# Transformer layer: gated rotary attention with top-4 mixture of experts

A Trainium2 kernel in Tile, and a series of changes to it. Each change is traced through the code, then its result is given.

The kernel first runs attention, spatial gating, normalisation and routing over 512 tokens, then takes the 32 experts in the steps of `PLAN`, each with an up projection, a gated activation and a down projection. Expert weights stream over the sync queue into rings of `raw` tiles in the order of `todo`, while the tensor engine accumulates in three two-bank `acc` slots of PSUM and uses two `misc` slots for transposes. Follow-up work is written as generators: `swiglu` and `outputs` wait in queues, preparation and scatter wait in `side`, and `pump`, `flush` or `drain` emits them between matmuls. Tile supplies semaphores and slots, and `in_order` keeps each engine's instructions in the order in which the code traces them. A conditional tail computes the tokens that exceed the slots given to an expert.

## The inputs

The reference program's inputs, by name, type and shape:

~~~text
x: float32 [1, 512, 1024]
positions: int32 [1, 512]
ln_in_g: float32 [1024]
ln_in_b: float32 [1024]
w_in: float32 [1, 1024, 1792]
b_in: float32 [1, 1792]
sinks: float32 [1, 8]
gn_g: float32 [1, 64]
gn_b: float32 [1, 64]
w_s: float32 [1, 8, 128, 128]
b_s: float32 [1, 8, 128]
w_out: float32 [1, 1024, 1024]
b_out: float32 [1, 1024]
ln1_g: float32 [1, 1024]
ln1_b: float32 [1, 1024]
w_router: float32 [1, 1024, 32]
b_router: float32 [1, 32]
w_gate_up: float32 [1, 32, 1024, 2048]
b_gate_up: float32 [1, 32, 2048]
w_down: float32 [1, 32, 1024, 1024]
b_down: float32 [1, 32, 1024]
ln2_g: float32 [1, 1024]
ln2_b: float32 [1, 1024]
~~~

## The kernel

This version passes the check below. Parts that the changes do not touch are left out, as marked.

~~~python
import math
from contextlib import ExitStack, contextmanager
import numpy as np
import concourse.bass as bass
import concourse.tile as tile
from concourse import mybir
from concourse._compat import with_exitstack
from concourse.masks import make_identity
F32 = mybir.dt.float32
F32R = mybir.dt.float32r
BF = mybir.dt.bfloat16
F16 = mybir.dt.float16
I32 = mybir.dt.int32
U32 = mybir.dt.uint32
U8 = mybir.dt.uint8
AF = mybir.ActivationFunctionType
OP = mybir.AluOpType
AX = mybir.AxisListType
PSUM = bass.MemoryType.PSUM
P = 128
D = 1024
S = 512
T = S // P
KT = D // P
HD = 64
NQ = 8
NKV = 2
E = 32
TOPK = 4
EPS = 1e-5
ALPHA = 2.0 ** 0.25
SEED = 1597463007.0 - 4194304.0
MAGIC = 12582912.0
NEG = -1e30
NRING_A = 3
NRING_B = 5
NRING_C = 2
FETCH = 8
XTB = 5
HTB = 4
NSPLIT = 6
NSPLIT_M = 4
NEAR = 3
FILL1 = [1, 4, 2, 3, 3, 3, 4, 1, 6]
FILL2 = [6, 4, 4, 6, 10, 3, 3, 6, 2]
GN = [4, 4, 4, 5]
GNM = [1, 0, 0, 0]
RES = [0, 2, 2, 5, 8]
LOOK = 4
AHEAD = 2
GRAB = [9, 6, 3, 3]
WARM = [6, 8]
INV_FREQ = [float(v) for v in np.float32(500000.0) ** (-np.arange(0, 16, 2, dtype=np.float32) / np.float32(16))]
def _bits(v, n):
    m, e = math.frexp(v)
    return math.ldexp(round(math.ldexp(m, n)), e - n)
# ... lines 57 to 66 left out
PIF = 3.1415925
PLAN = "N XX SS SS L SS L SS L SS L SS L SS L SS L SS L SS N"
@with_exitstack
def kernel_body(ctx: ExitStack, tc: tile.TileContext, x, pos, gb_in, w_in, b_in, sinks,
                      gn_g, gn_b, w_sT, b_sT, w_out, b_out, ln1_g, ln1_b, w_router, b_router,
                      w_gu, b_gu, w_dn, b_dn, ln2_g, ln2_b, out, plan=PLAN):
    nc = tc.nc
    def rows(ap, n):
        return bass.AP(tensor=ap.tensor, offset=ap.offset, ap=[[0, P], [1, n]])
    const = ctx.enter_context(tc.tile_pool(name="const", bufs=1))
    ring = ctx.enter_context(tc.tile_pool(name="ring", bufs=NRING_A, reuse_waits="tile"))
    dram = ctx.enter_context(tc.tile_pool(name="dram", bufs=1, space=bass.MemoryType.DRAM))
    h1d = dram.tile([S, D], F32, name="h1d")
    keep = ctx.enter_context(tc.tile_pool(name="keep", bufs=1))
    late = ExitStack()
    psp = ExitStack()
    ps = [psp.enter_context(tc.tile_pool(name="psp", bufs=1, space=PSUM))]
    def ps_pair(tag):
        return ps[0].tile([P, 2, 512], F32, name=tag)
    def ps_one():
        return ps[0].tile([P, 512], F32, name="accA", bufs=T)
    def ps_acc():
        return ps[0].tile([P, 2, 512], F32, name="acc", bufs=3)
    def ps_m():
        return ps[0].tile([P, 512], F32, name="misc", bufs=2)
    rings = [(ring, NRING_A)]
    turn = [0]
    def ring_tile(shape):
        if len(rings) == 1:
            return ring.tile(shape, F32, name="raw")
        i = turn[0]
        turn[0] = (i + 1) % sum(n for _, n in rings)
        for pool, n in rings:
            if i < n:
                return pool.tile(shape, F32, name="raw")
            i -= n
    def load_w(src):
        raw = ring_tile([P, 4, 512])
        nc.sync.dma_start(out=raw, in_=src)
        return raw
    last = {}
    @contextmanager
    def in_order():
# ... lines 110 to 112 left out
        for i in traced[n:]:
            if i.engine in last:
                tc.add_manual_dep(i, last[i.engine].name, mybir.DependencyInfo(
                    mybir.DependencyClass.NoSync, mybir.DependencyReason.DATA), reason="in_order")
            last[i.engine] = i
    def split_half(src, eng=None):
        hi = split.tile([P, 2, 512], F32R, name="hi")
        lo = split.tile([P, 2, 512], F32R, name="lo")
        nc.scalar.copy(out=hi, in_=src)
        (eng or nc.vector).tensor_sub(lo, src, hi)
        return hi, lo
    class Stream:
        def __init__(self):
            self.raw, self.parts, self.taken, self.done = [], {}, 0, 0
        def add(self, raw):
            self.raw.append(raw)
        def ahead(self, eng=None):
            raw = self.raw[self.done // 2]
            self.parts[self.done] = split_half(raw[:, 2 * (self.done % 2):2 * (self.done % 2) + 2], eng)
            self.done += 1
        def take(self, look=LOOK, eng=None):
            q = self.taken
            self.taken += 1
            while self.done <= q + look and self.done < 2 * len(self.raw):
                self.ahead(eng)
            return self.parts.pop(q)
    stream = Stream()
    def neg_rsqrt(pool, dst, src, shape, scale, tag, vec=None):
        w = pool.tile([P, 3] + shape, F32, name=tag, bufs=2)
# ... lines 142 to 155 left out
    def finish(pool, mv, n):
        rb = pool.tile([P, 2, n], F32, name="rb%d" % n, bufs=2)
        neg_rsqrt(pool, rb[:, 0], mv[:, :, 1], [n], 1.0, "nr%d" % n)
        nc.vector.tensor_mul(rb[:, 1], mv[:, :, 0], rb[:, 0])
        nc.vector.tensor_scalar(rb[:, 0], rb[:, 0], -1.0, None, op0=OP.mult)
        return rb[:, 0], rb[:, 1]
    words = plan.split()
    nx, nl, ns = 2 * words.count("XX"), words.count("L") + words.count("N"), 2 * words.count("SS")
    assert words[0] == words[-1] == "N" and nx + nl + ns == E
    nxt = {"X": 1, "L": 1 + nx, "S": nx + nl}
    steps = []
    for i, w in enumerate(words):
        n = len(w)
        kind = "L" if w == "N" else w[0]
        if i:
            steps.append((w, list(range(nxt[kind], nxt[kind] + n))))
            nxt[kind] += n
        else:
            steps.append((w, [0]))
    def halved(i):
        return steps[i][0] == "L"
    def units(i):
        w, rs = steps[i]
        if w == "XX":
            return [(rs[0], 0, False), (rs[1], 0, False), (rs[0], P, True)]
        return [(rs[0], 0, w == "SS")]
    def parts(i, u):
        if u[2]:
            return [(0, slice(0, 64)), (1, slice(64, P))]
        return [(steps[i][1].index(u[0]), slice(0, P))]
    order = keep.tile([1, E], I32, name="order")
    guw = w_gu.rearrange("o e (k p) n -> o e k p n", p=P)
    guv = w_gu.rearrange("o e (k q p) (g c j) -> o e k q p c g j", p=P, q=2, g=2, c=2)
    dnv = w_dn.rearrange("o e (k p q) d -> o e k p (q d)", p=P, q=2)
    regs = {}
    def expert(i, m):
        r = steps[i][1][m]
        if i == 0:
            return 0
        if r not in regs:
            regs[r] = nc.sync.value_load(order[0:1, r:r + 1], min_val=0, max_val=E - 1)
        return regs[r]
    weights = []
    class Weights:
        def __init__(self, i, raw):
            self.raw, self.left, self.parts = raw, 2 * halved(i), []
    unused = [0]
    def split_ahead(n):
        for w in weights[:NEAR]:
            while w.left and unused[0] < n:
                split_next(w)
    def split_next(w):
# ... lines 208 to 210 left out
        hi, lo = (msplit.tile([P, 2, 512], F32R, name=a) for a in ("hi", "lo"))
        nc.scalar.copy(out=hi, in_=w.raw[:, 2 * h:2 * h + 2])
        nc.vector.tensor_sub(lo, w.raw[:, 2 * h:2 * h + 2], hi)
        w.parts.append((hi, lo))
    def fetch(i, m, j):
        e = expert(i, m)
        raw = ring_tile([P, 4, 512])
        sel = e if i == 0 else bass.ds(e, 1)
        if j < 8 and steps[i][0] != "XX":
            src = guw[0, e, j] if i == 0 else guw[0, sel, j].rearrange("o p n -> p (o n)")
            nc.sync.dma_start(out=raw.rearrange("p a b -> p (a b)"), in_=src)
        elif j < 8:
            c, k = divmod(j, 4)
            for q in range(2):
                nc.sync.dma_start(out=raw[:, 2 * q:2 * q + 2],
                                  in_=guv[0, sel, k, q, :, c].rearrange("o p g j -> p (o g) j"))
        else:
            src = dnv[0, e, j - 8] if i == 0 else dnv[0, sel, j - 8].rearrange("o p n -> p (o n)")
            nc.sync.dma_start(out=raw.rearrange("p a b -> p (a b)"), in_=src)
        weights.append(Weights(i, raw))
    def fetch_cols(i, m, c):
        raw = ring_tile([P, 4, 512])
        for j in range(2):
            src = dnv[0, bass.ds(expert(i, m), 1), 2 + j].rearrange("o p (q d) -> p (o q) d", q=2)
            nc.sync.dma_start(out=raw[:, 2 * j:2 * j + 2], in_=src[:, :, c * 512:(c + 1) * 512])
        weights.append(Weights(i, raw))
    NS = len(steps)
    seq = [(0, "U"), (0, "D0"), (0, "D1")]
    for i in range(1, NS):
        down = [(i - 1, "D0"), (i - 1, "D1")] if i > 1 and steps[i - 1][0] != "XX" else []
        if steps[i][0] == "XX":
            seq += down + [(i, "A"), (i, "B"), (i, "D0"), (i, "D1")]
        else:
            seq += [(i, "U")] + down
    seq += [(NS - 1, "D0"), (NS - 1, "D1")]
    span = {"U": range(0, 8), "A": range(0, 4), "B": range(4, 8), "D0": range(8, 10), "D1": range(10, 12)}
    todo = [(i, m, j) for i, ph in seq for j in span[ph] for m in range(len(steps[i][1]))]
    def fetch_next():
        if todo:
            i, m, j = todo.pop(0)
            if i < NS - 1 or j < 10:
                fetch(i, m, j)
            else:
                fetch_cols(i, m, j - 10)
    def pick(ap, k):
        a = (k // 2) * 2 * P + k % 2
        return ap[:, a:a + 2 * P - 1:2]
    ident = const.tile([P, P], F32)
    make_identity(nc, ident)
    hn = keep.tile([P, T, D], F32, name="hn")
    with ExitStack() as pc:
        def rpool(stack, name, bufs):
            return stack.enter_context(tc.tile_pool(name=name, bufs=bufs, side="right", reuse_waits="tile"))
# ... lines 264 to 268 left out
        identr = pin.tile([P, P], F32R, name="identr")
# ... lines 270 to 274 left out
        gbt = pst.tile([16, P], F32, name="gbt")
        post = pst.tile([P, T], I32, name="post")
        nc.sync.dma_start(out=hn[:, 0], in_=xs[:, 0])
        nc.scalar.dma_start(out=gbt, in_=gb_in)
        nc.scalar.dma_start(out=post, in_=pos)
        raws = [load_w(win[:, 0:4, 0:512])]
        nc.sync.dma_start(out=hn[:, 1], in_=xs[:, 1])
        raws.append(load_w(win[:, 4:8, 0:512]))
        for t in (2, 3):
            nc.sync.dma_start(out=hn[:, t], in_=xs[:, t])
        ones = pst.tile([P, P], F32, name="ones")
        nc.gpsimd.memset(ones, 1.0)
        mlow = pin.tile([P, P], F32, name="mlow")
        nc.gpsimd.affine_select(out=mlow, in_=ones, pattern=[[1, P]], compare_op=OP.is_ge, fill=0.0,
                                base=0, channel_multiplier=-1)
        mup = pin.tile([P, P], F32, name="mup")
        nc.gpsimd.affine_select(out=mup, in_=ones, pattern=[[-1, P]], compare_op=OP.is_gt, fill=0.0,
                                base=0, channel_multiplier=1)
        msel = pin.tile([P, P], U8, name="msel")
        tril = pin.tile([P, P], F32, name="tril")
# ... lines 295 to 297 left out
        inv = pst.tile([P, 8], F32, name="inv")
        for i in range(8):
            nc.gpsimd.memset(inv[:, i:i + 1], INV_FREQ[i])
        raw_kv = ring.tile([P, 4, 512], F32, name="raw")
# ... lines 302 to 304 left out
        bin_t = pin.tile([P, 768], F32, name="bin")
        nc.sync.dma_start(out=bin_t, in_=rows(b_in, 768))
        bg_raw = pst.tile([33, D], F32, name="bgr")
# ... lines 308 to 311 left out
        sink_t = pin.tile([P, NQ], F32, name="sink")
        bst = pin.tile([P, NQ], F32, name="bst")
        gng = pin.tile([P, HD], F32, name="gng")
        gnb = pin.tile([P, HD], F32, name="gnb")
        wst = pin.tile([P, NQ, P], F32, name="wst")
# ... lines 317 to 320 left out
        bo = pin.tile([P, D], F32, name="bo")
# ... lines 322 to 333 left out
        gb = pst.tile([P, 2, KT], F32, name="gb")
        nc.vector.tensor_copy(gb.rearrange("p a k -> p (a k)"), gbp[:, 0:16])
        tT = pw.tile([P, 2, KT, S], F32R, name="tT")
        def split_T(src_p, k):
            nc.scalar.copy(out=tT[:, 0, k], in_=src_p)
            nc.vector.tensor_sub(tT[:, 1, k], src_p, tT[:, 0, k])
        def three(o, t, k, hi, lo, first, last):
            a = tT[:, 0, k, t * P:(t + 1) * P]
            b = tT[:, 1, k, t * P:(t + 1) * P]
            nc.tensor.matmul(o, lhsT=a, rhs=hi, start=first, stop=False)
            nc.tensor.matmul(o, lhsT=a, rhs=lo, start=False, stop=False)
            nc.tensor.matmul(o, lhsT=b, rhs=hi, start=False, stop=last)
        st = {}
        def bn(t, j):
            if t not in st:
                st[t] = wk.tile([P, 2, 6], F32, name="st%d" % t, bufs=1)
            nc.vector.bn_stats(st[t][:, j], hn[:, t, j * 512:(j + 1) * 512])
        def norm_in(ts):
            mv = wk.tile([P, len(ts), 2], F32, name="mv%d" % len(ts))
# ... lines 353 to 357 left out
        def turn_in(ts, q, eng):
# ... lines 359 to 362 left out
            hf = pst.tile([P, kn, n * P], F32, name="hf%d" % n, bufs=2)
# ... lines 364 to 380 left out
        def query(t, q):
            hi, lo = wq[q]
            for j in range(2):
                k = 2 * q + j
                three(accq[t], t, k, hi[:, j], lo[:, j], k == 0, k == KT - 1)
        def keyval(t, q):
            hi, lo = (w.rearrange("p a b -> p (a b)").rearrange("p (k n) -> p k n", n=256) for w in wkv[q])
            for j in range(4):
                k = 4 * q + j
                three(akv[:, t], t, k, hi[:, j], lo[:, j], k == 0, k == KT - 1)
        NA = T * 8
        trm = pin.tile([P, 3, NA], F32, name="trm")
        def rotary():
            posf = pst.tile([P, T], F32, name="posf")
            nc.gpsimd.tensor_copy(posf, post)
            ang = pst.tile([P, T, 8], F32, name="ang")
# ... lines 397 to 399 left out
            mq = pst.tile([P, 4, NA], F32, name="mq")
            v = nc.gpsimd
            pr = pst.tile([P, 3, NA], F32, name="pr")
            def mul_add(a, n, c):
                p = pr if len(a.shape) == 3 else pr[:, 0]
                v.tensor_scalar(p, n, c, None, op0=OP.mult)
                v.tensor_add(a, a, p)
            def rnd(dst, src, scale):
                v.tensor_scalar(dst, src, scale, MAGIC, op0=OP.mult, op1=OP.add)
                v.tensor_scalar(dst, dst, -MAGIC, None, op0=OP.add)
# ... lines 410 to 417 left out
            nred = pst.tile([P, 3, NA], F32, name="nred")
            def reduce(a, n):
                rnd(n, a, 1.0 / PI2)
                for cc in (C1, C2, C3):
                    mul_add(a, n, -cc)
# ... lines 423 to 435 left out
        with in_order():
# ... lines 437 to 476 left out
            sc = pin.tile([P, 2, T, 8], F32, name="sc")
# ... lines 478 to 482 left out
            bg = pin.tile([33, D], F32R, name="bg")
            nc.scalar.copy(out=bg, in_=bg_raw)
            nc.vector.tensor_sub(bg[32:33], bg_raw[32:33], bg[32:33])
            oner = pin.tile([33, P], F32R, name="oner")
# ... lines 487 to 490 left out
        qk = pin.tile([P, T, 640], F32, name="qk")
        vt = pin.tile([P, T, 128], F32, name="vt")
        gu = pin.tile([P, T, 512], F32, name="gu")
        gv = pin.tile([P, T, 512], F32, name="gv")
        gvh = gv.rearrange("p t (h d) -> p t h d", d=HD)
        kT = att.tile([P, NKV, 2, S], F32R, name="kT")
        def rope(t0, c0, nh):
# ... lines 498 to 500 left out
            r = pin.tile([P, 4] + sh[1:], F32, name="rp%d" % nh)
# ... lines 502 to 508 left out
        def bias_q(t):
            nc.vector.tensor_add(qk[:, t, 0:512], accq[t], bin_t[:, 0:512])
        def bias_kv(t):
            nc.vector.tensor_add(qk[:, t, 512:640], akv[:, t, 0:128], bin_t[:, 512:640])
            nc.vector.tensor_add(vt[:, t], akv[:, t, 128:256], bin_t[:, 640:768])
# ... lines 514 to 556 left out
        def out_half(t, k, parts=None):
            hi, lo = (parts or first[1])[k % 4 // 2]
            three(first[0][t], t, k, hi[:, k % 2], lo[:, k % 2], k == 0, k == KT - 1)
        fill = gating()
        def run(n):
            for _ in range(n):
                next(fill, None)
        H, hT_ = {}, {}
        def heads(n):
            kh = att.tile([P, NKV, 2, 2, HD], F32R, name="kh")
# ... lines 567 to 570 left out
            qh = att.tile([P, NQ, 2, HD], F32R, name="qh")
# ... lines 572 to 583 left out
        def turn_q(n, g):
# ... lines 585 to 588 left out
            qT = att.tile([P, 4, P], F32R, name="qT", bufs=2)
            nc.scalar.copy(out=qT, in_=pt.rearrange("p (h q) -> p h q", h=4))
            hT_[n, g] = qT
        A = {}
        empty = [att.tile([P, 4, P], F32, name="sb", bufs=2) for _ in range(2)]
        for sb in empty:
            nc.gpsimd.memset(sb, NEG)
        def scores(n, g):
# ... lines 597 to 602 left out
            if n:
                sb = att.tile([P, 4, P], F32, name="sb", bufs=2)
# ... lines 605 to 608 left out
        def largest(n, g):
            sp, sb = A[n, g]
            nc.vector.copy_predicated(sb, msel[:, None, :].to_broadcast([P, 4, P]), sp[:, :, P:256])
            sm = att.tile([P, 5, 4], F32, name="sm", bufs=2)
# ... lines 613 to 624 left out
        def turn_p(n, g):
# ... lines 626 to 630 left out
            pcur = att.tile([P, 4, P], F32, name="pcur", bufs=2)
            nc.vector.tensor_mul(pcur, ptv, mlow[:, None, :].to_broadcast([P, 4, P]))
            pprv = None
            if n:
                pprv = att.tile([P, 4, P], F32, name="pprv", bufs=2)
# ... lines 636 to 649 left out
        def weighted(n, g):
            po, sm = A.pop((n, g))
            nc.vector.tensor_tensor(qk[:, n, g * 256:(g + 1) * 256].rearrange("p (h d) -> p h d", d=HD),
                                    po[:, 0:256].rearrange("p (h d) -> p h d", d=HD),
                                    sm[:, 4, :, None].to_broadcast([P, 4, HD]), op=OP.mult)
        def gate_norm():
            gm = pin.tile([P, 2, T, NQ], F32, name="gm")
# ... lines 657 to 770 left out
        rt = ctx.enter_context(tc.tile_pool(name="rt", bufs=1, reuse_waits="tile"))
        ring_b = late.enter_context(tc.tile_pool(name="ringb", bufs=NRING_B, reuse_waits="tile"))
        rings.insert(0, (ring_b, NRING_B))
        wk2 = rpool(pc, "wk2", 2)
        l1 = [wk2.tile([P, D], F32, name="bc") for _ in range(2)]
# ... lines 776 to 778 left out
        wr = wk2.tile([P, KT, E], F32, name="wr", bufs=1)
        nc.sync.dma_start(out=wr, in_=w_router.rearrange("o (k p) e -> p (o k) e", p=P))
        lb = wk2.tile([KT, P], F32, name="lb", bufs=1)
        nc.sync.dma_start(out=lb, in_=ln1_b.rearrange("o (k p) -> (o k) p", p=P))
        brt = wk2.tile([P, E], F32, name="brt", bufs=1)
        nc.sync.dma_start(out=brt, in_=rows(b_router, E))
        wrh = wk2.tile([P, KT, 2, E], F32R, name="wrh", bufs=1)
# ... lines 786 to 788 left out
        def iota(tile_ap, n, base=0, cm=0):
            nc.gpsimd.iota(tile_ap, pattern=[[1, n]], base=base, channel_multiplier=cm,
                           allow_small_or_imprecise_dtypes=True)
        prow = rt.tile([P, 1], F32, name="prow")
        iota(prow, 1, cm=1)
        ie = rt.tile([P, E], F32, name="ie")
        iota(ie, E)
        slot1 = rt.tile([P, 2 * P], F16, name="slot1")
        nc.gpsimd.memset(slot1[:, 192:256], -1.0)
        iota(slot1[:, 0:192], 192, base=1)
        itok = rt.tile([P, S], F16, name="itok")
        iota(itok, S)
        oneb = rt.tile([P, P], BF, name="oneb")
        nc.gpsimd.memset(oneb, 1.0)
        before = rt.tile([P, P], BF, name="before")
        nc.gpsimd.affine_select(out=before, in_=oneb, pattern=[[1, P]], compare_op=OP.is_gt, fill=0.0,
                                base=0, channel_multiplier=-1)
        onec = rt.tile([P, 1], F32, name="onec")
        nc.gpsimd.memset(onec, 1.0)
        oner1 = wk2.tile([1, P], F32, name="oner1", bufs=1)
        nc.gpsimd.memset(oner1, 1.0)
        base = rt.tile([P, E], F32, name="base")
        nc.vector.tensor_scalar(base, ie, -1.0, float(E - 1), op0=OP.mult, op1=OP.add)
        nc.vector.memset(base[:, 0:1], 1.0e6)
        tmpc = rt.tile([P, 4], F32, name="tmpc")
# ... lines 814 to 820 left out
        onee = wk2.tile([P, E], F32, name="onee", bufs=1)
        nc.gpsimd.memset(onee, 1.0)
        hit = wk2.tile([P, 1], F32, name="hit", bufs=1)
        hitb = wk2.tile([P, 1], BF, name="hitb", bufs=1)
        zro = wk2.tile([P, E], F32, name="zro", bufs=1)
        nc.gpsimd.memset(zro, 0.0)
        aux = rt.tile([P, T, E, 4], F32R, name="aux")
        aux0 = rt.tile([P, T, 2], F32, name="aux0")
        pm3 = rt.tile([P, 3, E], F32R, name="pm3")
# ... lines 830 to 834 left out
        two = wk2.tile([2 * E, E], F32, name="two", bufs=1)
        for j in range(2):
            nc.gpsimd.tensor_copy(two[j * E:(j + 1) * E], ident[j * E:(j + 1) * E, j * E:(j + 1) * E])
        bt = rt.tile([P, D], F32R, name="bt")
        braw = wk2.tile([P, D], F32, name="gm", bufs=2)
# ... lines 840 to 843 left out
        G = keep.tile([P, T, E], F32, name="G")
        M2 = rt.tile([P, T, E], BF, name="M2")
        def router_bias():
            pt = ps_m()
            nc.tensor.transpose(pt[:, 0:KT], lb, ident[0:KT, 0:KT])
            lbT = wk2.tile([P, KT], F32, name="lbT", bufs=1)
# ... lines 850 to 854 left out
            row = wk2.tile([1, E], F32, name="row", bufs=1)
# ... lines 856 to 861 left out
        Q, L = {}, {}
        def second(t, ks):
            if t not in L:
                L[t] = ps_one() if t else ps_pair("accD")[:, 0]
            for k in ks:
                hi, lo = sp2[2 + k // 2]
                three(L[t], t, k, hi[:, k % 2], lo[:, k % 2], k == 0, k == KT - 1)
        def add(t, c):
            if t not in Q:
                Q[t] = wk2.tile([P, 4], F32, name="q1")
# ... lines 872 to 874 left out
        def center(t):
            q = Q[t]
            nc.vector.tensor_scalar(q[:, 2:3], q[:, 0:1], q[:, 1:2], -1.0 / D, op0=OP.add, op1=OP.mult)
            hT = L[t, "h"] = wk2.tile([P, KT, 2, P], F32R, name="hT", bufs=1)
            nc.scalar.activation(hT.rearrange("p k a q -> p (k a q)")[:, 0:D], hn[:, t], AF.Square, bias=q[:, 2:3], scale=1.0, accum_out=q[:, 3:4])
            gm = L[t, "g"] = wk2.tile([P, D], F32, name="gm", bufs=2)
# ... lines 881 to 883 left out
        def newton(t):
            r = Q[t][:, 3:4]
            neg_rsqrt(wk, r, r, [1], 1.0 / D, "nr1", nc.gpsimd)
# ... lines 887 to 897 left out
        def logits(t):
# ... lines 899 to 902 left out
            lt = wk.tile([2 * E, 2 * P], F32, name="lt")
            nc.scalar.copy(out=lt, in_=pl[0:2 * E, 0:2 * P])
            L[t, "t"] = lt
        def gather_logits(t):
            lt = L[t, "t"]
            pl = L[t, "l"] = ps_m()
            for j in range(2):
                nc.tensor.matmul(pl[:, 0:E], lhsT=lt[:, j * P:(j + 1) * P], rhs=two, start=j == 0, stop=j == 1)
# ... lines 911 to 919 left out
        def store(t):
            nc.scalar.dma_start(out=h1d[t * P:(t + 1) * P, :], in_=hn[:, t])
        def route(t):
            lg = wk.tile([P, E], F32, name="lg")
            nc.vector.scalar_tensor_tensor(lg, L[t, "l"][:, 0:E], Q[t][:, 3:4], brt, op0=OP.mult, op1=OP.add)
            L[t, "lg"] = lg
        def first_hit(t):
            lg = L[t, "lg"]
            above = wk.tile([P, E], F32, name="above")
# ... lines 929 to 936 left out
        def pick4(t):
            lg = L[t, "lg"]
            m8 = wk.tile([P, 8], F32, name="m8")
            i8 = wk.tile([P, 8], U32, name="i8")
            tk = rt.tile([P, 4, 4], F32, name="tk", bufs=2)
# ... lines 942 to 947 left out
            eq = rt.tile([P, 4, E], F32, name="eq", bufs=2)
# ... lines 949 to 968 left out
        def place_own(t):
            nc.tensor.matmul(pp[0][:, t * E:(t + 1) * E], lhsT=before, rhs=M2[:, t], start=t == 0, stop=True)
        oh0 = rt.tile([P, T, P], F32, name="oh")
        v0 = rt.tile([P, T], F32, name="v0")
        xp = []
        def place0(t):
            nc.vector.scalar_tensor_tensor(v0[:, t:t + 1], pp[0][:, t * E:t * E + 1], 1.0, M2[:, t, 0:1],
                                           op0=OP.add, op1=OP.mult)
            nc.vector.tensor_scalar(oh0[:, t], slot1[:, 0:P], v0[:, t:t + 1], None, op0=OP.is_equal)
        def warm(n):
            o = ps_one() if n else None
            for _ in range(n):
                nc.tensor.matmul(o, lhsT=oneb, rhs=oneb[:, None, :].to_broadcast([P, 4, P]), start=True, stop=True)
        def grab(t, k):
            if not xp:
                xp.extend([ps_one(), ps_one()])
            nc.tensor.matmul(xp[k // 4][:, k % 4 * P:(k % 4 + 1) * P], lhsT=hn[:, t, k * P:(k + 1) * P], rhs=oh0[:, t],
                             start=t == 0 and k % 4 == 0, stop=t == T - 1 and k % 4 == 3)
        grabbed = [(t, k) for t in range(T) for k in range(KT)]
        def grabs(n):
            for _ in range(n):
                grab(*grabbed.pop(0))
# ... lines 991 to 993 left out
        with in_order():
            for t in range(T):
# ... lines 996 to 1014 left out
                if t == 0:
                    next(rb)
                if t:
                    gather_logits(t - 1)
# ... lines 1019 to 1023 left out
                if t == 0:
                    next(rb)
                second(t, range(7, 8))
                add(t, 1)
# ... lines 1028 to 1050 left out
            first_hit(t)
            grabs(len(grabbed))
            pick4(t)
    mw = late.enter_context(tc.tile_pool(name="mw", bufs=2, reuse_waits="tile"))
    moe = late.enter_context(tc.tile_pool(name="moe", bufs=1, reuse_waits="tile"))
    XT, XG, SL, YH = {}, {}, {}, {}
    u0 = (0, 0, False)
    tab = mw.tile([P, T, 4, E], F32R, name="hT", bufs=HTB)
    tabf = tab.bitcast(F32)
    vpos = moe.tile([P, T, E], F32, name="vpos")
    perm = moe.tile([P, E], F32, name="perm")
    over = keep.tile([1, E + 1], I32, name="over")
    god = dram.tile([P, T, E], F32, name="god")
    msplit = late.enter_context(tc.tile_pool(name="msplit", bufs=NSPLIT_M, reuse_waits="tile"))
    if NRING_C:
        rings.append((late.enter_context(tc.tile_pool(name="ringc", bufs=NRING_C, reuse_waits="tile")), NRING_C))
# ... lines 1067 to 1069 left out
    def routing():
        M4 = mw.tile([P, T, 4, E], BF, name="sh", bufs=1)
# ... lines 1072 to 1079 left out
        cc = moe.tile([P, 2], F32, name="cc")
        nc.vector.tensor_copy(cc[:, 0:1], pc_[:, 0:1])
        nc.vector.scalar_tensor_tensor(cc[:, 1:2], cc[:, 0:1], float(E), tmpc[:, 2:3], op0=OP.mult, op1=OP.add)
        rowk = mw.tile([P, E], F32, name="capr", bufs=1)
# ... lines 1084 to 1093 left out
        warm(WARM[1])
    groups = [u for i in range(NS) for u in units(i)]
    step_of = {u: i for i in range(NS) for u in units(i)}
    def prep_t(u):
        both = u != u0 and halved(step_of[u])
        xT = [mw.tile([P, KT, P], F32R if both else F32, name="xT", bufs=XTB) for _ in range(1 + both)]
        XT[u] = xT
        xg = None if u == u0 else XG.pop(u)
        for c in range(2):
# ... lines 1103 to 1113 left out
            yield
    def drain(g):
        for _ in g:
            pass
# ... lines 1118 to 1132 left out
    ps[0] = ctx.enter_context(tc.tile_pool(name="ps", bufs=1, space=PSUM, reuse_waits="tile"))
    ps_m()
    trt = mw.tile([P, S], F32R, name="sh", bufs=1)
    def tables():
# ... lines 1137 to 1150 left out
        capr = mw.tile([P, E], F32, name="capr", bufs=1)
# ... lines 1152 to 1155 left out
        gover = mw.tile([P, T, E], F32, name="hT", bufs=HTB)
        nc.vector.tensor_tensor(gover, vpos, capr[:, None, :].to_broadcast([P, T, E]), op=OP.is_gt)
        ovs = mw.tile([P, E], F32, name="capr2", bufs=1)
# ... lines 1159 to 1162 left out
        ovt = mw.tile([1, 1], F32, name="ovt", bufs=1)
        nc.vector.reduce_sum(ovt, pg[0:1, 0:E], axis=AX.X)
        nc.vector.tensor_copy(over[:, E:E + 1], ovt)
        gsum = rt.tile([P, T, E], F32, name="oh")
# ... lines 1167 to 1170 left out
    def residual():
        braw = mw.tile([3 * E, D], F32, name="sg")
        for j in range(3):
            nc.sync.dma_start(out=braw[j * E:(j + 1) * E], in_=b_dn[0])
        bdn = mw.tile([3 * E, D], F32R, name="y")
# ... lines 1176 to 1185 left out
    def prep(u):
        r, off, pair = u
        oh = rt.tile([P, T, P], F32R, name="oh")
# ... lines 1189 to 1200 left out
        sl = mw.tile([P, 4], F32, name="sl", bufs=6 + AHEAD)
        idx = mw.tile([P, 1], I32, name="idx", bufs=AHEAD + 1)
# ... lines 1203 to 1208 left out
        xg = mw.tile([P, D], F32, name="xg", bufs=AHEAD)
# ... lines 1210 to 1213 left out
    def scatter(u):
        sh = mw.tile([P, S], F32R, name="sh", bufs=1)
# ... lines 1216 to 1227 left out
    urgent, later = [], []
    def pump(n=1):
        for _ in range(n):
            clock[0] += 1
            for q in (urgent, later):
                while q and next(q[0], q) is q:
                    q.pop(0)
                if q:
                    break
            else:
                pump_side()
    def pump_side():
        for ent in list(side):
            if ent[1] <= clock[0]:
                try:
                    ent[1] = clock[0] + (next(ent[0]) or 0)
                    return
                except StopIteration:
                    side.remove(ent)
    def flush(*queues):
        for q in queues or (urgent, later):
            while q:
                drain(q.pop(0))
    def drain_all():
        while side:
            drain(side.pop(0)[0])
    def chain(gs):
        for g in gs:
            yield from g
    def products(i, u, outs, lhs, q, ws, first, last):
        if halved(i):
            hi, lo = ws[0].parts[q]
            for g in range(2):
                nc.tensor.matmul(outs[g], lhsT=lhs[0], rhs=hi[:, g], start=first, stop=False)
                nc.tensor.matmul(outs[g], lhsT=lhs[0], rhs=lo[:, g], start=False, stop=False)
            for g in range(2):
                nc.tensor.matmul(outs[g], lhsT=lhs[1], rhs=hi[:, g], start=False, stop=last)
        else:
            for g in range(2):
                for m, cs in parts(i, u):
                    nc.tensor.matmul(outs[g][cs], lhsT=lhs[0][:, cs], rhs=ws[m].raw[:, 2 * q + g], start=first, stop=last)
    def slots0():
# ... lines 1270 to 1272 left out
        SL[u0] = mw.tile([P, 4], F32, name="sl", bufs=6 + AHEAD)
        nc.vector.tensor_copy(SL[u0][:, 0:2], pa0[:, 0:2])
        yield
    side += [[slots0(), 2], [tables(), 0], [residual(), 0]]
    state = {}
    def begin(i):
        us = units(i)
        sels = []
        for r, off, pair in us:
            sel = mw.tile([P, P], F32R, name="sel", bufs=4)
            if pair:
                for q in range(2):
                    nc.vector.tensor_copy(sel[:, q * 64:q * 64 + 64], perm[:, r + q:r + q + 1].to_broadcast([P, 64]))
            else:
                nc.vector.tensor_copy(sel, perm[:, r:r + 1].to_broadcast([P, P]))
            sels.append(sel)
        state[i] = dict(us=us, sels=sels, pend=[], hT={}, dn=None)
    def load_group(u):
        n = groups.index(u)
        if u not in XG:
            yield from prep(u)
            yield 6
        yield from prep_t(u)
        for v in groups[n + 1:n + 1 + AHEAD]:
            if v not in SL:
                yield from prep(v)
    def plan_prep(i):
        if i + 1 < NS:
            side.insert(2 if i == 0 else 0, [chain([load_group(u) for u in units(i + 1)]), 0])
    def swiglu(i, u, acc, c):
        st = state[i]
        if len(st["pend"]) > 1:
            turn_act(i)
        g = mw.tile([P, 2, 512], F32, name="sg")
        nc.vector.tensor_scalar(g[:, 0], acc[:, 0], 7.0, None, op0=OP.min)
        nc.scalar.activation(g[:, 0], g[:, 0], AF.Gelu_apprx_sigmoid)
        yield
        nc.vector.tensor_scalar(g[:, 1], acc[:, 1], 7.0, -7.0, op0=OP.min, op1=OP.max)
        nc.vector.scalar_tensor_tensor(g[:, 1], g[:, 1], 1.0, g[:, 0], op0=OP.add, op1=OP.mult)
        def tr():
            pt = ps_m()
            for j in range(4):
                nc.tensor.transpose(pt[:, j * P:(j + 1) * P], pick(g[:, 1], j), ident)
            both = halved(i)
            hT = st["hT"][u, c] = [mw.tile([P, 4, P], F32R if both else F32, name="hT", bufs=HTB) for _ in range(1 + both)]
            pv = pt.rearrange("p (k s) -> p k s", k=4)
            nc.scalar.copy(out=hT[0], in_=pv)
            if both:
                nc.vector.tensor_sub(hT[1], pv, hT[0])
        st["pend"].append(tr)
        yield
    def take(i):
        ws = []
        for _ in steps[i][1]:
            fetch_next()
            ws.append(weights.pop(0))
        return ws
    def ready(i, ws, q):
        if halved(i):
            if len(ws[0].parts) <= q:
                split_next(ws[0])
            unused[0] -= 1
        room = NSPLIT_M - halved(i)
        while ws[0].left and unused[0] < room:
            split_next(ws[0])
        split_ahead(room)
    def bias(sel, a, c):
        for g in range(2):
            nc.tensor.matmul(a[:, g], lhsT=sel[g * E2:(g + 1) * E2],
                             rhs=bt[g * E2:(g + 1) * E2, c * 512:(c + 1) * 512], start=True, stop=False)
    def turn_act(i):
        st = state.get(i)
        if st and st["pend"]:
            st["pend"].pop(0)()
            return True
    def phase_up(i):
        st = state[i]
        u = st["us"][0]
        flush(urgent)
        accs = [ps_acc(), ps_acc()]
        for c in range(2):
            bias(st["sels"][0], accs[c], c)
        for k in range(KT):
            ws = take(i)
            for h in range(2):
                ready(i, ws, h)
                products(i, u, [accs[0][:, h], accs[1][:, h]], [x[:, k] for x in XT[u]], h, ws, False, k == KT - 1)
            if not (k > 1 and turn_act(i - 1)):
                pump(1 if halved(i) else 2)
        urgent.extend(swiglu(i, u, accs[c], c) for c in range(2))
    def phase_half(i, c):
        st = state[i]
        flush()
        accs = [ps_acc() for _ in st["us"]]
        for a, sel in zip(accs, st["sels"]):
            bias(sel, a, c)
        for k in range(KT):
            if k % 2 == 0:
                ws = take(i)
            ready(i, ws, k % 2)
            for u, a in zip(st["us"], accs):
                products(i, u, [a[:, 0], a[:, 1]], [x[:, k] for x in XT[u]], k % 2, ws, False, k == KT - 1)
            if not (c and k > 3 and turn_act(i)):
                pump(2)
        urgent.extend(swiglu(i, u, a, c) for u, a in zip(st["us"], accs))
    def phase_down(i, half):
        st = state[i]
        if half == 0:
            flush()
        while (half or len(st["hT"]) < len(st["us"]) or steps[i][0] != "XX") and turn_act(i):
            pass
        if half == 0:
            st["dn"] = [ps_acc() for _ in st["us"]]
            if i == NS - 1:
                st["dn"].append(ps_acc())
        for k in range(half * 4, half * 4 + 4):
            if k % 2 == 0:
                ws = take(i)
            ready(i, ws, k % 2)
            for u, a in zip(st["us"], st["dn"]):
                b = st["dn"][1] if i == NS - 1 else a
                products(i, u, [a[:, 0], b[:, 1]], [h[:, k % 4] for h in st["hT"][u, k // 4]], k % 2, ws, k == 0, k == KT - 1)
            if not (half and k > 4 and direct(i + 1) and turn_act(i + 1)):
                if halved(i):
                    pump()
                elif k % 2:
                    pump(2)
    def direct(i):
        return i < NS and (i == NS - 1 or steps[i + 1][0] == "XX") and steps[i][0] != "XX"
    scat = []
    def settle(left=0):
        while len(scat) > left:
            ent = scat.pop(0)
            if ent in side:
                side.remove(ent)
                drain(ent[0])
    def output(u, a, y, c):
        gcol = SL[u][:, 1:2]
        nc.scalar.activation(y[:, 0, c], a, AF.Copy, scale=gcol)
        yield
        nc.vector.scalar_tensor_tensor(y[:, 1, c], a, gcol, y[:, 0, c], op0=OP.mult, op1=OP.subtract)
    def y_tile(u):
        settle(1)
        YH[u] = mw.tile([P, 2, 2, 512], F32R, name="y")
        return YH[u]
    def outputs(i):
        for u, a in zip(state[i]["us"], state[i]["dn"]):
            y = y_tile(u)
            for c in range(2):
                yield from output(u, a[:, c:c + 1], y, slice(c, c + 1))
                yield
            scat.append([scatter(u), 0])
            side.append(scat[-1])
    ov = out.rearrange("o (t p) d -> p (o t) d", p=P)
    def norm_params():
        gb2 = ring.tile([P, 4, 512], F32, name="raw").rearrange("p a b -> p (a b)").rearrange("p (a d) -> p a d", d=D)
        nc.sync.dma_start(out=gb2[:, 0], in_=rows(ln2_g, D))
        nc.sync.dma_start(out=gb2[:, 1], in_=rows(ln2_b, D))
        nc.gpsimd.tensor_scalar(gb2[:, 0], gb2[:, 0], -1.0, None, op0=OP.mult)
        return gb2
    HALVES = [slice(0, 512), slice(512, D)]
    def half_stats(w, t, c, junk):
        nc.vector.tensor_scalar(w[:, 1, c, t:t + 1], w[:, 0, c, t:t + 1], -2.0 / D, None, op0=OP.mult)
        nc.scalar.activation(junk, hn[:, t, HALVES[c]], AF.Square, bias=w[:, 1, c, t:t + 1], scale=1.0,
                             accum_out=w[:, 2, c, t:t + 1])
# ... lines 1438 to 1466 left out
    def early_stats(w):
        drain(row_stats(w, slice(0, 2), nc.gpsimd))
        nc.gpsimd.tensor_mul(w[:, 1, 0, 0:2], w[:, 3, 0, 0:2], w[:, 3, 1, 0:2])
    def norm_out(w, gb2, left):
        zs = [ring.tile([P, 4, 512], F32, name="raw") for _ in range(2)]
# ... lines 1472 to 1474 left out
        def some(n):
            for _ in range(n):
                next(left, None)
        def store(t, c):
            nc.sync.dma_start(out=ov[:, t, c], in_=z[t][:, c])
        def first(t, c):
            nc.vector.scalar_tensor_tensor(z[t][:, c], hn[:, t, c], m[:, t:t + 1], gb2[:, 0, c], op0=OP.add, op1=OP.mult)
        def second(t, c):
            nc.vector.scalar_tensor_tensor(z[t][:, c], z[t][:, c], r[:, t:t + 1], gb2[:, 1, c], op0=OP.mult, op1=OP.add)
            store(t, c)
        def scaled(t, c):
            nc.scalar.activation(z[t][:, c], hn[:, t, c], AF.Identity, scale=r[:, t:t + 1], bias=nr[:, t:t + 1])
# ... lines 1487 to 1513 left out
    def ending():
        i = NS - 1
        st = state[i]
        u = st["us"][0]
        drain_all()
        gb2 = norm_params()
        sh = mw.tile([P, S], F32R, name="sh", bufs=1)
        nc.vector.tensor_scalar(sh, itok, SL[u][:, 0:1], None, op0=OP.is_equal)
        acc, y = st["dn"], y_tile(u)
        w = mw.tile([P, E], F32, name="capr", bufs=1).rearrange("p (a c t) -> p a c t", c=2, t=T)
        junk = ps_acc()[:, 0]
        def place(t, c):
            pt = ps_m()
            for j in range(2):
                nc.tensor.matmul(pt, lhsT=sh[:, t * P:(t + 1) * P], rhs=y[:, j, c], start=j == 0, stop=j == 1)
            h = hn[:, t, c * 512:(c + 1) * 512]
            nc.vector.scalar_tensor_tensor(h, pt, 1.0, h, op0=OP.mult, op1=OP.add, accum_out=w[:, 0, c, t:t + 1])
        for c in range(2):
            ws = take(i)
            for k in range(4, KT):
                for m, cs in parts(i, u):
                    nc.tensor.matmul(acc[c][cs, c], lhsT=st["hT"][u, 1][0][:, k % 4, cs], rhs=ws[m].raw[:, k - 4],
                                     start=False, stop=k == KT - 1)
        outs = [output(u, acc[c][:, c:c + 1], y, slice(c, c + 1)) for c in range(2)]
        with in_order():
            drain(outs[0])
            next(outs[1])
            blocks = [(t, c) for c in range(2) for t in range(T)]
            for q, (t, c) in enumerate(blocks):
                place(t, c)
                if q == 1:
                    drain(outs[1])
                if q:
                    half_stats(w, *blocks[q - 1], junk)
                if q == 6:
                    early_stats(w)
            half_stats(w, *blocks[-1], junk)
            norm_out(w, gb2, row_stats(w, slice(2, 4), nc.vector))
    with in_order():
        for i, ph in seq:
            if ph in ("U", "A"):
                begin(i)
                plan_prep(i)
            if i == NS - 1 and ph == "D1":
                break
            if ph == "U":
                phase_up(i)
            elif ph in ("A", "B"):
                phase_half(i, int(ph == "B"))
            else:
                phase_down(i, int(ph == "D1"))
            if i == 0:
                flush()
            if ph in ("U", "B"):
                for ent in [e for e in side if e not in scat]:
                    side.remove(ent)
                    drain(ent[0])
            if ph == "D1":
                later.append(outputs(i))
                state.pop(i - 1, None)
        flush()
    ending()
    late.close()
    rings[:] = [(ring, NRING_A)]
    some = nc.values_load(over[0:1, E:E + 1], min_val=0, max_val=S * TOPK)
    with tc.If(some > 0), ExitStack() as po:
        ob = po.enter_context(tc.tile_pool(name="ob", bufs=1))
        ow = po.enter_context(tc.tile_pool(name="ow", bufs=2))
        xa = ob.tile([P, 2, KT, S], F32R, name="xa")
        ha = ob.tile([P, 2, KT, S], F32R, name="ha")
        for t in range(T):
            xt = ow.tile([P, D], F32, name="xt")
            nc.sync.dma_start(out=xt, in_=h1d[t * P:(t + 1) * P, :])
            for k in range(KT):
                pt = ps_m()
                nc.tensor.transpose(pt[:, 0:P], xt[:, k * P:(k + 1) * P], ident)
                nc.vector.tensor_copy(xa[:, 0, k, t * P:(t + 1) * P], pt[:, 0:P])
                nc.vector.tensor_sub(xa[:, 1, k, t * P:(t + 1) * P], pt[:, 0:P], xa[:, 0, k, t * P:(t + 1) * P])
        gun = w_gu.rearrange("o e (k p) (g c j) -> o e k p g c j", p=P, g=2, c=4)
        dnn = w_dn.rearrange("o e (k p) (c j) -> o e k p c j", p=P, c=2)
        with tc.For_i(0, E, 1) as rv:
            more = nc.values_load(over[0:1, bass.ds(rv, 1)], min_val=0, max_val=S)
            with tc.If(more > 0):
                ev = nc.sync.value_load(order[0:1, bass.ds(rv, 1)], min_val=0, max_val=E - 1)
                gcol = ow.tile([P, T], F32, name="gcol")
                nc.sync.dma_start(out=gcol, in_=god[:, :, bass.ds(rv, 1)].rearrange("p t o -> p (t o)"))
                def dense(src, c, k, raw_src, accs):
                    raw = ow.tile([P, 512], F32, name="raw2")
                    nc.sync.dma_start(out=raw.rearrange("p (g j) -> p g j", j=raw_src.shape[-1]), in_=raw_src)
                    hi = ow.tile([P, 512], F32R, name="hi2")
                    lo = ow.tile([P, 512], F32R, name="lo2")
                    nc.scalar.copy(out=hi, in_=raw)
                    nc.vector.tensor_sub(lo, raw, hi)
                    for t in range(T):
                        o = accs[t // 2][:, t % 2]
                        a, b = (src[:, j, k, t * P:(t + 1) * P] for j in range(2))
                        nc.tensor.matmul(o, lhsT=a, rhs=hi, start=k == 0, stop=False)
                        nc.tensor.matmul(o, lhsT=a, rhs=lo, start=False, stop=False)
                        nc.tensor.matmul(o, lhsT=b, rhs=hi, start=False, stop=k == KT - 1)
                for c in range(4):
                    br = ow.tile([P, 2, 256], F32, name="br")
# ... lines 1615 to 1619 left out
                    for t in range(T):
                        g = ow.tile([P, 2, 256], F32, name="g2")
# ... lines 1622 to 1641 left out
        w = ob.tile([P, 4, 2, T], F32, name="w")
        for c in range(2):
            nc.vector.reduce_sum(w[:, 0, c], hn[:, :, c * 512:(c + 1) * 512], axis=AX.X)
            for t in range(T):
                half_stats(w, t, c, ow.tile([P, 512], F32, name="raw2"))
        early_stats(w)
        norm_out(w, norm_params(), row_stats(w, slice(2, 4), nc.vector))
_OUT = (1, 512, 1024)
# ... lines 1650 to 1661 left out
def kernel(**inputs):
# ... lines 1663 to 1666 left out
    for name, a in _layout(inputs).items():
        arrays[f"in_{name}_dram"] = a
        args.append(nc.dram_tensor(f"in_{name}_dram", a.shape, mybir.dt.from_np(a.dtype), kind="ExternalInput").ap())
    args.append(nc.dram_tensor("out_0_dram", _OUT, F32, kind="ExternalOutput").ap())
# ... lines 1671 to 1675 left out
~~~

## The check

Each version is built for the chip and then run in the instruction-level simulator with its race detector on. The run must end, and the outputs must be finite and agree with the reference within bounds. A version can fail by a data race (a PSUM bank conflict among them), a semaphore race, a deadlock, NaN or inf, wrong values, a read of memory that it has not written, or a refusal by the build. The simulator fills memory that was never written with NaN and refuses most reads of bytes that still belong to an earlier tile. Tile gives a tile its slot at its first write; tiles of one tag take their slots in the order in which the code first writes them, while other ready work may be reordered; a deadlock over slots is found when the kernel is built.

## Change 1, to the kernel above

~~~diff
--- before.py
+++ after.py
@@ -1225,16 +1225,13 @@
                 yield
     side = []
     clock = [0]
-    urgent, later = [], []
+    urgent = []
     def pump(n=1):
         for _ in range(n):
             clock[0] += 1
-            for q in (urgent, later):
-                while q and next(q[0], q) is q:
-                    q.pop(0)
-                if q:
-                    break
-            else:
+            while urgent and next(urgent[0], urgent) is urgent:
+                urgent.pop(0)
+            if not urgent:
                 pump_side()
     def pump_side():
         for ent in list(side):
@@ -1244,10 +1241,9 @@
                     return
                 except StopIteration:
                     side.remove(ent)
-    def flush(*queues):
-        for q in queues or (urgent, later):
-            while q:
-                drain(q.pop(0))
+    def flush():
+        while urgent:
+            drain(urgent.pop(0))
     def drain_all():
         while side:
             drain(side.pop(0)[0])
@@ -1348,7 +1344,7 @@
     def phase_up(i):
         st = state[i]
         u = st["us"][0]
-        flush(urgent)
+        flush_up()
         accs = [ps_acc(), ps_acc()]
         for c in range(2):
             bias(st["sels"][0], accs[c], c)
@@ -1360,6 +1356,8 @@
             if not (k > 1 and turn_act(i - 1)):
                 pump(1 if halved(i) else 2)
         urgent.extend(swiglu(i, u, accs[c], c) for c in range(2))
+    def flush_up():
+        flush()
     def phase_half(i, c):
         st = state[i]
         flush()
@@ -1569,7 +1567,7 @@
                     side.remove(ent)
                     drain(ent[0])
             if ph == "D1":
-                later.append(outputs(i))
+                urgent.append(outputs(i))
                 state.pop(i - 1, None)
         flush()
     ending()
~~~

The change merges the queue `later` into `urgent`, so `outputs(i)` waits in the queue of the `swiglu` work and `phase_up` drains it through `flush_up` before taking accumulators. Two things are to be checked: whether every `outputs(i)` has read its `dn` tile before `ps_acc` hands that `acc` slot to a later phase, and whether each `swiglu` in `urgent` has run before `phase_down` looks up `st["hT"]`.

`urgent.append(outputs(i))` runs after each `D1` but the last. The `flush()` at half 0 has emptied `urgent` by then and the down phases queue nothing, so `outputs(i)` stands alone there. The next entry of `seq` is a `U`, the `A` of `XX`, or `(NS - 1, "D0")`. Each drains first: `flush_up()` precedes `accs = [ps_acc(), ps_acc()]`, and `flush()` precedes the other `ps_acc` calls. Draining emits both `output` generators, four reads of every `dn` tile. Even the three `dn` tiles of `XX`, which fill all three `acc` slots, have their last reads traced before step 2 asks for two tiles.

`phase_up` queues two `swiglu` generators, `phase_half` three. `phase_down` at half 0 calls `flush()`, so all of step i's have appended their `tr` to `st["pend"]`. For a step other than `XX` the `while` then turns every one still pending. For `XX`, the third `swiglu` of `A`, k = 4 and 5 of `B` and the third `swiglu` of `B` have turned four by then, in queue order the three `c` = 0 ones and one more, and `D1` turns the rest before k = 4. Every lookup finds its key.

Verdict: it passes the check.

Result: the version passed the check.

## Change 2, on top of change 1

~~~diff
--- before.py
+++ after.py
@@ -65,7 +65,7 @@
 R2H = _bits(R2, 11)
 R2L = R2 - R2H
 PIF = 3.1415925
-PLAN = "N XX SS SS L SS L SS L SS L SS L SS L SS L SS L SS N"
+PLAN = "N SS XX SS L SS L SS L SS L SS L SS L SS L SS L SS N"
 @with_exitstack
 def kernel_body(ctx: ExitStack, tc: tile.TileContext, x, pos, gb_in, w_in, b_in, sinks,
                       gn_g, gn_b, w_sT, b_sT, w_out, b_out, ln1_g, ln1_b, w_router, b_router,
@@ -1560,8 +1560,6 @@
                 phase_half(i, int(ph == "B"))
             else:
                 phase_down(i, int(ph == "D1"))
-            if i == 0:
-                flush()
             if ph in ("U", "B"):
                 for ent in [e for e in side if e not in scat]:
                     side.remove(ent)
~~~

The change moves the first `SS` step of `PLAN` ahead of `XX` and removes the extra `flush()` after each phase of step 0. Two things are to be checked: whether `outputs(0)` and the `swiglu` work of step 0 are drained before their `acc` slots are taken again, and whether the five `xT` slots suffice when the three `XX` units load during `phase_up(1)`.

`phase_up(0)` takes two `acc` tiles and leaves two `swiglu` generators in `urgent`. The loop over `side` drains what is left there next, as the `pump(2)` calls of `phase_up(0)` already did in part, with those two tiles held. `phase_down(0, 0)` then calls `flush()`, which emits both reads of each tile before `st["dn"]` takes one. After `(0, "D1")` comes `(1, "U")`: `flush_up()` drains `outputs(0)`, four reads of that `dn`, ahead of the two new tiles. `SL[u0]` exists, since the `pump(2)` calls of `phase_up(0)` emitted `slots0`. Each `acc` tile is read before its slot is needed.

`plan_prep(1)` inserts `load_group` for the three `XX` units. Neither `SS` nor `XX` is halved, so `both` is false and `prep_t` makes one `xT` tile per unit. With the tiles of `u0` and of step 1 that makes 1 + 1 + 3 = 5, exactly `XTB = 5`, even if none is released. The next load, for step 3, is inserted at `begin(2)`, when every reader of the first two tiles has been traced.

Verdict: it passes the check.

Result: the version passed the check.

## Change 3, on top of change 1

~~~diff
--- before.py
+++ after.py
@@ -235,13 +235,16 @@
             nc.sync.dma_start(out=raw[:, 2 * j:2 * j + 2], in_=src[:, :, c * 512:(c + 1) * 512])
         weights.append(Weights(i, raw))
     NS = len(steps)
-    seq = [(0, "U"), (0, "D0"), (0, "D1")]
+    seq = [(0, "U")]
     for i in range(1, NS):
-        down = [(i - 1, "D0"), (i - 1, "D1")] if i > 1 and steps[i - 1][0] != "XX" else []
-        if steps[i][0] == "XX":
-            seq += down + [(i, "A"), (i, "B"), (i, "D0"), (i, "D1")]
+        down = [(i - 1, "D0"), (i - 1, "D1")]
+        up = [(i, "A"), (i, "B"), (i, "D0"), (i, "D1")] if steps[i][0] == "XX" else [(i, "U")]
+        if steps[i - 1][0] == "XX":
+            seq += up
+        elif steps[i][0] == "XX":
+            seq += down + up
         else:
-            seq += [(i, "U")] + down
+            seq += up + down
     seq += [(NS - 1, "D0"), (NS - 1, "D1")]
     span = {"U": range(0, 8), "A": range(0, 4), "B": range(4, 8), "D0": range(8, 10), "D1": range(10, 12)}
     todo = [(i, m, j) for i, ph in seq for j in span[ph] for m in range(len(steps[i][1]))]
@@ -1560,8 +1563,6 @@
                 phase_half(i, int(ph == "B"))
             else:
                 phase_down(i, int(ph == "D1"))
-            if i == 0:
-                flush()
             if ph in ("U", "B"):
                 for ent in [e for e in side if e not in scat]:
                     side.remove(ent)
~~~

The change rewrites how `seq` is built, letting step 0's down phases follow an up phase of step 1 unless that is `XX`, and removes step 0's `flush()`. Two things are to be checked: whether `seq` and `todo` still list each phase once in a usable order, and whether draining `side` before step 0's `swiglu` work leaves the `acc`, `misc` and `sg` slots obtainable.

With `XX` as step 1, i = 1 gives `down` = `(0, "D0")`, `(0, "D1")`. `steps[0][0]` is "N", so `seq += down + up` appends them and then `A`, `B`, `D0`, `D1` of step 1. At i = 2 the previous step is `XX`, so only `(2, "U")` is added; from i = 3 on each step adds its `U` and the previous `D0`, `D1`. The last two entries close step NS - 1. Each phase appears once, and `todo`, built from `seq`, gives the same order that `take` pops.

After `(0, "U")` two `acc` tiles are unread and no `swiglu` has run. Draining `side` therefore meets both `sg` slots without pending activations, and `residual` writes `braw` there first. `phase_down(0, 0)` then flushes: two `swiglu` tiles fit two `sg` slots and read both `acc` tiles, and two `tr` calls each use one of two `misc` slots. Their two `hT` tiles with `tab` and `gover` make four, equal to `HTB`. `outputs(0)` is drained by the `flush()` of `phase_half(1, 0)` before its three `acc` tiles. The slots stay obtainable.

Verdict: it passes the check.

Result: the version passed the check.

## Change 4, on top of change 3

~~~diff
--- before.py
+++ after.py
@@ -65,7 +65,7 @@
 R2H = _bits(R2, 11)
 R2L = R2 - R2H
 PIF = 3.1415925
-PLAN = "N XX SS SS L SS L SS L SS L SS L SS L SS L SS L SS N"
+PLAN = "N SS XX SS L SS L SS L SS L SS L SS L SS L SS L SS N"
 @with_exitstack
 def kernel_body(ctx: ExitStack, tc: tile.TileContext, x, pos, gb_in, w_in, b_in, sinks,
                       gn_g, gn_b, w_sT, b_sT, w_out, b_out, ln1_g, ln1_b, w_router, b_router,
@@ -185,7 +185,7 @@
         return [(steps[i][1].index(u[0]), slice(0, P))]
     order = keep.tile([1, E], I32, name="order")
     guw = w_gu.rearrange("o e (k p) n -> o e k p n", p=P)
-    guv = w_gu.rearrange("o e (k q p) (g c j) -> o e k q p c g j", p=P, q=2, g=2, c=2)
+    guv = w_gu.rearrange("o e (k q p) (g c j) -> o e k p q c g j", p=P, q=2, g=2, c=2)
     dnv = w_dn.rearrange("o e (k p q) d -> o e k p (q d)", p=P, q=2)
     regs = {}
     def expert(i, m):
@@ -221,9 +221,8 @@
             nc.sync.dma_start(out=raw.rearrange("p a b -> p (a b)"), in_=src)
         elif j < 8:
             c, k = divmod(j, 4)
-            for q in range(2):
-                nc.sync.dma_start(out=raw[:, 2 * q:2 * q + 2],
-                                  in_=guv[0, sel, k, q, :, c].rearrange("o p g j -> p (o g) j"))
+            src = guv[0, sel, k, :, :, c].rearrange("o p q g j -> p (o q) g j")
+            nc.sync.dma_start(out=raw.rearrange("p (q g) j -> p q g j", g=2), in_=src)
         else:
             src = dnv[0, e, j - 8] if i == 0 else dnv[0, sel, j - 8].rearrange("o p n -> p (o n)")
             nc.sync.dma_start(out=raw.rearrange("p a b -> p (a b)"), in_=src)
@@ -1300,8 +1299,6 @@
             side.insert(2 if i == 0 else 0, [chain([load_group(u) for u in units(i + 1)]), 0])
     def swiglu(i, u, acc, c):
         st = state[i]
-        if len(st["pend"]) > 1:
-            turn_act(i)
         g = mw.tile([P, 2, 512], F32, name="sg")
         nc.vector.tensor_scalar(g[:, 0], acc[:, 0], 7.0, None, op0=OP.min)
         nc.scalar.activation(g[:, 0], g[:, 0], AF.Gelu_apprx_sigmoid)
@@ -1378,10 +1375,10 @@
         urgent.extend(swiglu(i, u, a, c) for u, a in zip(st["us"], accs))
     def phase_down(i, half):
         st = state[i]
-        if half == 0:
+        if half == 0 or steps[i][0] == "XX":
             flush()
-        while (half or len(st["hT"]) < len(st["us"]) or steps[i][0] != "XX") and turn_act(i):
-            pass
+            while turn_act(i):
+                pass
         if half == 0:
             st["dn"] = [ps_acc() for _ in st["us"]]
             if i == NS - 1:
~~~

The change puts `SS` before `XX`, loads each `XX` up tile with one DMA through a reordered `guv`, drops the `turn_act` call in `swiglu`, and makes `phase_down` turn all pending activations. Two things are to be checked: whether three pending `swiglu` tiles of `XX` can share two `sg` slots, and whether six activations can pass through four `hT` slots before the down matmuls.

`XX` is step 2. `phase_half(2, 0)` fills all three `acc` slots and queues three `swiglu` generators, which the `flush()` opening `phase_half(2, 1)` drains. The first two take both `sg` slots, read their `acc` tiles and append a `tr` to `st["pend"]`. The removed lines called `turn_act` there; now the third reaches `nc.vector.tensor_scalar(g[:, 0], acc[:, 0], ...)` with both slots held. Only the transposes in `tr` end those holds, and the next `turn_act(2)` is traced after k = 4 of `B`.

Before k = 0, `B` needs three `acc` tiles. Two get the freed slots; the third `bias` matmul waits for the slot of A's third tile, whose reader is the blocked `swiglu`. `in_order` puts the transposes behind that `bias` on the tensor engine. So `sg` waits for transposes, they wait for `acc`, and `acc` waits for `sg`. Weight loads stall behind it as the ring stays full.

Six `hT` tiles in four slots are first met in `phase_down(2, 0)`, traced after this circle. The new `PLAN` also moves step 1's `value_load` of `order` forward, but the slot deadlock is found at build, before any such read runs.

Verdict: it deadlocks.

Result: the version deadlocked.

~~~text
DeadlockException: Deadlock detected!
Tile sg_3000 (needed by I-3001, InstTensorScalarPtr from kernel.py::1303) is waiting for a slot of tag 'sg' (without tag= or offset=, a tile's tag is its name) of pool 'mw' (bufs=2); all of that tag's slots are held by sg_2990, sg_2995.
Tile acc_3007 (needed by I-3012, InstMatmult from kernel.py::1337) is waiting for a slot of tag 'acc' (without tag= or offset=, a tile's tag is its name) of pool 'ps' (bufs=3); all of that tag's slots are held by acc_2832, acc_3005, acc_3006.
Tile raw_3014 (needed by I-3015, InstDMACopy from kernel.py::228) is waiting for a slot of tag 'raw' (without tag= or offset=, a tile's tag is its name) of pool 'ringb' (bufs=5); all of that tag's slots are held by raw_2798, raw_2934, raw_2936, raw_2970, raw_2972.
[cut]
~~~

## Change 5, to the kernel above

~~~diff
--- before.py
+++ after.py
@@ -216,14 +216,10 @@
         e = expert(i, m)
         raw = ring_tile([P, 4, 512])
         sel = e if i == 0 else bass.ds(e, 1)
-        if j < 8 and steps[i][0] != "XX":
-            src = guw[0, e, j] if i == 0 else guw[0, sel, j].rearrange("o p n -> p (o n)")
-            nc.sync.dma_start(out=raw.rearrange("p a b -> p (a b)"), in_=src)
-        elif j < 8:
+        if j < 8:
             c, k = divmod(j, 4)
-            for q in range(2):
-                nc.sync.dma_start(out=raw[:, 2 * q:2 * q + 2],
-                                  in_=guv[0, sel, k, q, :, c].rearrange("o p g j -> p (o g) j"))
+            src = guv[0, e, k, :, :, c] if i == 0 else guv[0, sel, k, :, :, c].rearrange("o p q g j -> p (o q) g j")
+            nc.sync.dma_start(out=raw.rearrange("p (q g) j -> p q g j", g=2), in_=src)
         else:
             src = dnv[0, e, j - 8] if i == 0 else dnv[0, sel, j - 8].rearrange("o p n -> p (o n)")
             nc.sync.dma_start(out=raw.rearrange("p a b -> p (a b)"), in_=src)
@@ -235,15 +231,13 @@
             nc.sync.dma_start(out=raw[:, 2 * j:2 * j + 2], in_=src[:, :, c * 512:(c + 1) * 512])
         weights.append(Weights(i, raw))
     NS = len(steps)
-    seq = [(0, "U"), (0, "D0"), (0, "D1")]
-    for i in range(1, NS):
-        down = [(i - 1, "D0"), (i - 1, "D1")] if i > 1 and steps[i - 1][0] != "XX" else []
-        if steps[i][0] == "XX":
-            seq += down + [(i, "A"), (i, "B"), (i, "D0"), (i, "D1")]
-        else:
-            seq += [(i, "U")] + down
-    seq += [(NS - 1, "D0"), (NS - 1, "D1")]
-    span = {"U": range(0, 8), "A": range(0, 4), "B": range(4, 8), "D0": range(8, 10), "D1": range(10, 12)}
+    seq = []
+    for i in range(NS):
+        alone = "XX" in (steps[i][0], steps[i - 1][0])
+        d1 = [(i - 1, "D1")] if i else []
+        seq += (d1 + [(i, "A")] if alone else [(i, "A")] + d1) + [(i, "B"), (i, "D0")]
+    seq.append((NS - 1, "D1"))
+    span = {"A": range(0, 4), "B": range(4, 8), "D0": range(8, 10), "D1": range(10, 12)}
     todo = [(i, m, j) for i, ph in seq for j in span[ph] for m in range(len(steps[i][1]))]
     def fetch_next():
         if todo:
~~~

The change runs every step's up projection as phases `A` and `B`, loads all up weights through `guv` with one DMA per tile, and places `D1` after the next step's `A` unless `XX` is involved. Two things are to be checked: whether the axes of `guv[0, sel, k, :, :, c]` match the rearranged `raw`, and whether `acc` and `hT` slots suffice when `A` separates `D0` from `D1`.

`guv` keeps the axis order `o e k q p c g j`, so `guv[0, sel, k, :, :, c]` has sizes 1, 2, 128, 2, 512. The new rearrange `"o p q g j -> p (o q) g j"` only names these axes: its p is the axis of 2 and its q the axis of 128. The source is 2 x 128 x 2 x 512, the view of `raw` is 128 x 2 x 2 x 512, and each is walked in its own order. Source row 128q + p of a block therefore lands at partition (128q + p) // 2, slot (128q + p) % 2. Step 0's source has the same order.

`products` multiplies `raw[:, 2 * q + g]` with `x[:, k]`, q = k % 2, a pairing for which the removed lines put row 128q + p at partition p. Now only rows 0 and 255 of each 256 are in place; row 128 goes to partition 64, slot 0.

Between `D0` and `D1`, one `dn` tile and one tile of the next `A` use two of three `acc` slots, and an `L` step turns four `hT` tiles against `HTB = 4`. Nothing stalls; each up projection sums wrong products.

Verdict: it gives wrong values.

Result: the version gave wrong values.

~~~text
output 0 (1, 512, 1024): relative error 1.550e-01 (under 2e-2 is asked for); farthest at (0, 35, 235): 0.854114830493927 for 3.60473895072937
~~~
